# A change to a kernel

A Trainium2 kernel in raw Bass. Each change is traced through the code before it is run; then its result is given, and at the end why.

## The inputs

From the reference program:

~~~python
D_MODEL = 1024
BATCH = 1
SEQ = 2048
DEPTH = 1
DEC_BATCH = 8
DEC_SEQ = 8
PAST_LEN = 4096
PAGE_SIZE = 128
HEAD_DIM = 64
ATTN_WIDTH = D_MODEL // 2
N_HEADS = ATTN_WIDTH // HEAD_DIM
N_KV_HEADS = 2
Q_PER_KV = N_HEADS // N_KV_HEADS
KV_WIDTH = N_KV_HEADS * HEAD_DIM
N_IDX_HEADS = 4
IDX_DIM = 64
TOPK_MAX = 256
Q_BLOCK = 128
ROPE_THETA = 10000.0
SSM_WIDTH = D_MODEL - ATTN_WIDTH
SSM_GROUP = 16
N_SSM_GROUPS = SSM_WIDTH // SSM_GROUP
SSM_STATE = 64
DT_MIN = 1e-3
DT_MAX = 1e-1
D_FF = 4 * D_MODEL
RMS_EPS = 1e-6
NEG = -1e30
OFF_Q = 0
OFF_K = OFF_Q + ATTN_WIDTH
OFF_V = OFF_K + KV_WIDTH
OFF_QI = OFF_V + KV_WIDTH
OFF_KI = OFF_QI + N_IDX_HEADS * IDX_DIM
OFF_WI = OFF_KI + IDX_DIM
OFF_U = OFF_WI + N_IDX_HEADS
IN_WIDTH = OFF_U + SSM_WIDTH
kernel_name = 'hymba_dsa_s5_decoder_step'
~~~

The reference program's inputs, by name, type and shape:

~~~text
x_prompt: float32 [1, 2048, 1024]
x_sample: float32 [8, 8, 1024]
cache_k: float32 [1, 320, 128, 2, 64]
cache_v: float32 [1, 320, 128, 2, 64]
cache_kidx: float32 [1, 320, 128, 64]
state_ssm_re: float32 [1, 8, 32, 64]
state_ssm_im: float32 [1, 8, 32, 64]
page_table: int32 [8, 32]
norm_mix_pre: float32 [1, 1024]
w_in: float32 [1, 1024, 1604]
lambda_re: float32 [1, 32, 64]
lambda_im: float32 [1, 32, 64]
log_dt: float32 [1, 32]
b_re: float32 [1, 32, 64, 16]
b_im: float32 [1, 32, 64, 16]
c_re: float32 [1, 32, 16, 64]
c_im: float32 [1, 32, 16, 64]
d_skip: float32 [1, 512]
w_glu: float32 [1, 512, 512]
b_glu: float32 [1, 512]
w_out: float32 [1, 1024, 1024]
norm_mix_post: float32 [1, 1024]
norm_ffn_pre: float32 [1, 1024]
w_up: float32 [1, 1024, 4096]
w_down: float32 [1, 4096, 1024]
norm_ffn_post: float32 [1, 1024]
~~~

## The kernel

This version passes the check below. Parts that the changes do not touch are left out, as marked.

~~~python
from contextlib import ExitStack
import numpy as np
import concourse.bass as bass
from concourse import mybir
from concourse.alu_op_type import AluOpType as ALU
ACT = mybir.ActivationFunctionType
AX = mybir.AxisListType
F32 = mybir.dt.float32
F32R = mybir.dt.float32r
I32 = mybir.dt.int32
BF16 = mybir.dt.bfloat16
P = 128
D = 1024
KD = D // P
SEQ = 2048
NPT = SEQ // P
NT = NPT + 1
NTOK = NT * P
DECB, DECT = 8, 8
NS = DECB * DECT
PAST = 4096
PAGE = 128
NPAGE = PAST // PAGE
HD = 64
NH, NKV, NIH = 8, 2, 4
# ... lines 26 to 29 left out
G, GC, SS = 32, 16, 64
GP = G // 2
CH = 8
NCH = NTOK // CH
NCP = SEQ // CH
# ... lines 35 to 38 left out
def inverse_root(dve, y, mean, root, tmp, step, done):
    dve.reciprocal(y, root).then_inc(step, 1)
    dve.wait_ge(step, done + 1)
    dve.tensor_tensor(tmp, y, y, ALU.mult).then_inc(step, 1)
    dve.wait_ge(step, done + 2)
    dve.tensor_tensor(tmp, tmp, mean, ALU.mult).then_inc(step, 1)
    dve.wait_ge(step, done + 3)
# ... lines 46 to 55 stand in the diff
        gpre = sb("gpre", [P, KD])
# ... lines 57 to 88 left out
        tr_ok, te_ok = sem("tr_ok"), sem("te_ok")
        copied = sem("copied")
        spent = [*w_ld, w_scaled, w_hi_ok, w_lo_ok, g_ld, *x_ld, sum_ok, rs_mid, rs_ok, mean_ok, root_ok, xhi_ok, xlo_ok,
                 proj_ok, pr_ok, ropeq, ropei, tr_ok, te_ok, copied]
        with nc.Block() as block:
            def store_tile(sp, t):
# ... lines 95 to 98 left out
                sp.dma_start(A[ko][a:a + m, :], qk[0:m, s, 8:10, :]).then_inc(out_ok[s], 16)
                sp.dma_start(A[io][a:a + m, :], qi[0:m, s, 4, :]).then_inc(out_ok[s], 16)
                sp.wait_ge(pr_ok, 4 * t + 4)
                sp.dma_start(A[vo][a:a + m, :], pr[0:m, s, OFF_V:OFF_QI]).then_inc(out_ok[s], 16)
                sp.dma_start(A["u_d"][t * P:(t + 1) * P, :], pr[:, s, OFF_U:IN_W]).then_inc(out_ok[s], 16)
# ... lines 104 to 109 stand in the diff
                sp.dma_start(xT[:, t % 2, :, :], A["xT_all"][t]).then_inc(x_ld[t % 2], 16)
                sp.dma_start(cs[:, t % 2, :], A["rope"][s, :]).then_inc(x_ld[t % 2], 16)
            @block.sync
            def _(sp):
                sp.dma_start(gpre[:], A["g_pre"]).then_inc(g_ld, 16)
                for k in range(KD):
                    if k >= 2:
                        sp.wait_ge(w_lo_ok, k - 1)
                    sp.dma_start(w_raw[:, k % 2, :], A["w_in"][k * P:(k + 1) * P, :]).then_inc(w_ld[k % 2], 16)
                    if k < 2:
                        load_tile(sp, k)
                for t in range(2, NT):
                    sp.wait_ge(xlo_ok, t - 1)
                    sp.wait_ge(sum_ok, t - 1)
                    sp.wait_ge(ropeq, 4 * (t - 1))
# ... lines 125 to 136 stand in the diff
                    act.wait_ge(x_ld[t % 2], 48 * (t // 2 + 1))
# ... lines 138 to 212 left out
                    dve.tensor_copy(R["V"][:, t, :], pr[:, s, OFF_V:OFF_QI])
                    dve.wait_ge(pr_ok, 4 * t + 3)
                    dve.tensor_copy(R["wi"][:, t, :], pr[:, s, OFF_WI:OFF_U]).then_inc(copied, 1)
# ... lines 216 to 221 left out
            def _(pool):
                for t in range(NT):
                    s = t % 2
                    pool.wait_ge(pr_ok, 4 * t + 3)
                    x = pr[:, s, OFF_QI:OFF_WI].rearrange("p (h d) -> p h d", d=HD)
                    cos = cs[:, s, None, 0:HD].to_broadcast([P, 5, HD])
                    sin = cs[:, s, None, HD:2 * HD].to_broadcast([P, 5, HD])
                    if t:
                        pool.wait_ge(ropei, 5 * t)
                    pool.tensor_tensor(t3[:], x, cos, ALU.mult).then_inc(ropei, 1)
                    pool.tensor_tensor(t4[:, :, 0:32], x[:, :, 32:64], sin[:, :, 0:32], ALU.mult).then_inc(ropei, 1)
                    pool.tensor_tensor(t4[:, :, 32:64], x[:, :, 0:32], sin[:, :, 32:64], ALU.mult).then_inc(ropei, 1)
                    pool.wait_ge(ropei, 5 * t + 3)
                    if t >= 2:
                        pool.wait_ge(tr_ok, 2 * (t - 1))
                        pool.wait_ge(out_ok[s], 96 * (t // 2))
                    pool.tensor_tensor(qi[:, s, 0:5], t3[:], t4[:], ALU.add).then_inc(ropei, 1)
                    pool.tensor_tensor(qi[:, s, 5], t3[:, 4], t4[:, 4], ALU.add).then_inc(ropei, 1)
            @block.tensor
            def _(pe):
# ... lines 242 to 277 left out
                for t in range(NT):
                    if t:
                        project(t)
                    if t:
# ... lines 282 to 291 stand in the diff
class Count:
    def __init__(self, eng, sem):
        self.eng, self.sem, self.n = eng, sem, 0
    def up(self, ins):
        ins.then_inc(self.sem, 1)
        self.n += 1
    def wait(self):
        self.eng.wait_ge(self.sem, self.n)
    def step(self, ins):
        self.up(ins)
        self.wait()
def complex_product(dve, c, o_r, o_i, a_r, a_i, b_r, b_i, x, y):
    c.up(dve.tensor_tensor(x, a_r, b_r, ALU.mult))
    c.up(dve.tensor_tensor(y, a_i, b_i, ALU.mult))
    c.wait()
    c.step(dve.tensor_tensor(y, x, y, ALU.subtract))
    c.step(dve.tensor_tensor(x, a_r, b_i, ALU.mult))
    c.step(dve.tensor_tensor(o_i, a_i, b_r, ALU.mult))
# ... lines 310 to 323 stand in the diff
        lamr, lami, ldt = sb("lamr", [P, GP]), sb("lami", [P, GP]), sb("ldt", [P, GP])
        br, bi = sb("br", [P, GP, GC]), sb("bi", [P, GP, GC])
# ... lines 326 to 421 stand in the diff
                act.activation(S(DT), ldt[:], ACT.Exp).then_inc(dt_ok, 1)
                act.wait_ge(decay_in, 1)
                act.activation(S(MAG), S(X), ACT.Exp).then_inc(decay_ok, 1)
                act.wait_ge(angles_ok, 1)
                act.activation(S(SIN), S(RS), ACT.Sin).then_inc(trig_ok, 1)
                act.activation(S(COS), S(RC), ACT.Sin).then_inc(trig_ok, 1)
                full = [0]
                def empty(out, fn, func=ACT.Copy, **kw):
                    i = full[0]
                    full[0] += 1
                    act.wait_ge(bank_full, i + 1)
                    act.activation(out, fn(ps[i % 8]), func, **kw).then_inc(bank_free, 1)
                four = lambda n: lambda b: b[:, :].rearrange("p (g m) -> p g m", g=4)[:, :, 0:n]
                for BT in (BTr, BTi):
                    for q in range(4):
                        empty(BT[:, 4 * q:4 * q + 4, :], four(P))
                for q in range(8):
# ... lines 439 to 467 stand in the diff
                tt = lambda o, a, b, op: c.step(dve.tensor_tensor(o, a, b, op))
# ... lines 469 to 476 stand in the diff
                    ts(S(k), S(TH), 1.0 / (2 * np.pi), turn, ALU.mult, ALU.add)
# ... lines 478 to 501 left out
                tt(S(X), S(AI), lamr[:], ALU.mult)
                tt(S(Y_), S(W_), lami[:], ALU.mult)
# ... lines 504 to 510 stand in the diff
                                    bc(AR), bc(AI), x16, y16)
                dve.tensor_scalar(S(W_), S(AI), -1.0, None, ALU.mult).then_inc(ba_ok, 1)
                dve.wait_ge(ba_ok, 1)
                c.step(dve.tensor_scalar(CAi[:, :, 0, :], CAi[:, :, 0, :], -1.0, None, ALU.mult))
# ... lines 515 to 522 stand in the diff
                    tt(S(X), S(X), S(Y_), ALU.add)
                    ts(S(X), S(X), -0.5, 1.5, ALU.mult, ALU.add)
# ... lines 525 to 535 left out
                while m < P:
                    if m > 1:
# ... lines 538 to 631 stand in the diff
                def bank():
                    i = filled[0]
                    filled[0] += 1
                    if i >= 8:
                        pe.wait_ge(bank_free, i - 7)
                    return ps[i % 8]
                pe.wait_ge(ba_ok, 1)
                for BA in (BAr, BAi):
                    for q in range(4):
                        b = bank()
                        for g in range(4):
# ... lines 643 to 649 stand in the diff
                        for k, (BA, CA) in enumerate(((BAr, CAr), (BAi, CAi))):
                            mm = pe.matmul(b[0:GC, i * P:(i + 1) * P], BA[half(g), g // 2, CH - 1, :],
                                           CA[half(g), g // 2, 0:CH, :], start=k == 0, stop=k == 1)
                    mm.then_inc(bank_full, 1)
                for t, n in enumerate(CT):
                    pe.wait_ge(ur_ok, t + 1)
                    for q in range(8):
                        b = bank()
# ... lines 658 to 709 stand in the diff
    nt = lambda g: 4 + (g == NG - 1)
# ... lines 711 to 722 left out
    SELECT = ((2, 3), (4, 5, 6, 7), (8, 9, 10, 11), (12, 13, 14, 15))
# ... lines 724 to 790 left out
    before = {u: None for u in feed}
# ... lines 792 to 925 left out
    m_d = nc.dram_tensor("m_d", (NPT, P, SEQ), BF16).ap()
    with ExitStack() as ctx:
# ... lines 928 to 933 stand in the diff
        at = [base]
# ... lines 935 to 939 left out
        X = [place_at(f"x_{n}", [P, KD, 512], F32R) for n in ("hi", "lo")]
        H = place_at("h", [P, 8 * 512], F32R)
        DN = place_at("dn", [P, 8 * 512], F32R)
        UP = place_at("up", [P, 4 * D], F32R)
# ... lines 944 to 946 left out
        part = place_at("part", [P, 2, 512])
# ... lines 948 to 1006 left out
        up = lambda c: (UP[:, (c % 2) * D:(c % 2) * D + D], UP[:, (2 + c % 2) * D:(3 + c % 2) * D])
# ... lines 1008 to 1039 left out
        sem = lambda n: ctx.enter_context(nc.semaphore(n + "_b"))
        pst = lambda n, s: ctx.enter_context(nc.psum_tensor(n, s, F32))
        ring = [pst(f"r{i}", [P, 512]) for i in range(RING)]
        sc = [pst(f"sc{i}", [P, 512]) for i in range(2)]
        tr = [pst(f"tr{i}", [P, 512]) for i in range(2)]
# ... lines 1045 to 1047 left out
        hi_ok, lo_ok, ring_full, free_act, free_dve = (sem(x) for x in ("hi_ok", "lo_ok", "ring_full", "free_act", "free_dve"))
# ... lines 1049 to 1054 left out
        x2_st, y_st = [sem(f"x2_st{i}_") for i in range(5)], [sem(f"y_st{i}_") for i in range(5)]
# ... lines 1056 to 1062 left out
        spt_ld, ss_ld, kic_ld, kv_ld = sem("spt_ld"), sem("ss_ld"), [sem(f"kic_ld{i}_") for i in range(3)], [[sem(f"kv_ld{i}_{b}_") for i in range(SLOTS)] for b in range(2)]
        dup_ok, wsel_ok, qiS_ok, sc_ready, rl_ok, wt_full, wt_ok = (sem(x) for x in ("dup_ok", "wsel_ok", "qiS_ok", "sc_ready", "rl_ok", "wt_full", "wt_ok"))
        strial_ok, scount_ok, sprep, ss_full, ss_free, snmx_ok, sprob_ok = (
# ... lines 1066 to 1071 stand in the diff
                eng.wait_ge(free_dve, freed_by[bank_no[key]][1])
            elif key[2] == 0:
                eng.wait_ge(free_act, freed_by[bank_no[key]][1])
# ... lines 1075 to 1104 left out
        with nc.Block() as block:
            @block.sync
            def _(sp):
# ... lines 1108 to 1213 left out
                def attend_step(s, j):
                    if j > 0 and (s, j) in bank_of and bank_of[s, j][1:] == (0, 0):
                        if bank_of[s, j][0] % 4 < 3:
# ... lines 1217 to 1222 stand in the diff
                sp.dma_start(sel[:], A["sel"]).then_inc(ss_ld, 16)
                sp.dma_start(newmask[:], A["newmask"]).then_inc(ss_ld, 16)
                for b in range(DECB):
# ... lines 1226 to 1231 stand in the diff
                sp.dma_start(q16[:], A["q_d"][NPT]).then_inc(ss_ld, 16)
# ... lines 1233 to 1256 left out
            def _(pe):
                def bank(key):
                    n = bank_no[key]
                    if n >= RING:
                        engine, v = freed_by[n - RING]
                        pe.wait_ge(free[engine], v)
                    return ring[n % RING]
# ... lines 1264 to 1438 left out
                def sample_part(u):
# ... lines 1440 to 1449 left out
                        sample_values(*u[1:])
# ... lines 1451 to 1457 stand in the diff
                        index(*u[1:])
# ... lines 1459 to 1740 left out
            def _(dve):
# ... lines 1742 to 1971 left out
                def sample_part(u):
# ... lines 1973 to 2001 left out
                    elif u[0] == "SO" and u[2] == 0:
# ... lines 2003 to 2006 left out
                        for k in range(4):
# ... lines 2008 to 2013 stand in the diff
                    elif u[0] == "S":
# ... lines 2015 to 2019 left out
def hybrid_layer(nc, A):
    A = dict(A)
    A["u_d"] = nc.dram_tensor("u_d", (NTOK, G * GC), F32).ap()
    q_d = nc.dram_tensor("q_d", (NT, P, 4 * P), F32).ap()
    qi_d = nc.dram_tensor("qi_d", (NT, P, 2 * P), F32).ap()
    A["wi_d"] = nc.dram_tensor("wi_d", (NS, NIH), F32).ap()
# ... lines 2026 to 2031 stand in the diff
        ident_ld, stored, fin_st, keys_pool, *out_ok = (ctx.enter_context(nc.semaphore(n)) for n in ("ident_ld", "stored", "fin_st", "keys_pool", "out_ok0", "out_ok1"))
        with nc.Block() as block:
            @block.sync
# ... lines 2035 to 2048 stand in the diff
# ... lines 2049 to 2105 left out
~~~

## The check

Each version is built for the chip and then run in the instruction-level simulator with its race detector on. The run must end, and the outputs must be finite and agree with the reference within bounds. A version can fail by a data race, a semaphore race, a deadlock, NaN or inf, wrong values, a read of memory that it has not written, or a refusal by the build. The simulator fills memory that was never written with NaN and refuses most reads of bytes that still belong to an earlier tile.

## Change 1, to the kernel above

~~~diff
--- before.py
+++ after.py
@@ -46,10 +46,11 @@
     dve.tensor_scalar(tmp, tmp, -0.5, 1.5, ALU.mult, ALU.add).then_inc(step, 1)
     dve.wait_ge(step, done + 4)
     return dve.tensor_tensor(y, y, tmp, ALU.mult)
-def project_inputs(nc, A, R, ident, out_ok, stored):
+def project_inputs(nc, A, ident, out_ok, stored):
     with ExitStack() as ctx:
         sb = lambda n, s, d=F32: ctx.enter_context(nc.sbuf_tensor(n + "_sb1", s, d))
         sem = lambda n: ctx.enter_context(nc.semaphore(n))
+        R = {n: sb(n, s) for n, s in (("kT", [P, NTOK]), ("kiT", [P, NTOK]), ("V", [P, NT, P]), ("wi", [P, NT, NIH]))}
         w_raw = sb("w_raw", [P, 2, IN_W])
         w_hi = sb("w_hi", [P, KD, IN_W], F32R)
         w_lo = sb("w_lo", [P, KD, IN_W], F32R)
@@ -104,6 +105,12 @@
                 sp.wait_ge(te_ok, 4 * t + 4)
                 sp.dma_start(A["q_d"][t], qT[:, s]).then_inc(out_ok[s], 16)
                 sp.dma_start(A["qi_d"][t], qiT[:, s]).then_inc(out_ok[s], 16)
+            def store_keys(sp, a, b):
+                sp.wait_ge(te_ok, 4 * b)
+                sp.wait_ge(copied, b)
+                for n in ("kT", "kiT"):
+                    sp.dma_start(A[n + "_d"][:, a * P:b * P], R[n][:, a * P:b * P]).then_inc(stored, 16)
+                sp.dma_start(A["V_d"][:, a:b], R["V"][:, a:b]).then_inc(stored, 16)
             def load_tile(sp, t):
                 s = slice(t * P, (t + 1) * P)
                 sp.dma_start(x_tok[:, t % 2, :], A["x_all"][s, :]).then_inc(x_ld[t % 2], 16)
@@ -125,12 +132,17 @@
                     sp.wait_ge(ropei, 5 * (t - 1))
                     load_tile(sp, t)
                     store_tile(sp, t - 2)
+                    if t == NT - 2:
+                        store_keys(sp, 0, NT - 3)
                 store_tile(sp, NT - 2)
                 store_tile(sp, NT - 1)
+                store_keys(sp, NT - 3, NT)
+                sp.dma_start(A["wi_all_d"], R["wi"][:]).then_inc(stored, 16)
+                sp.dma_start(A["wi_d"], R["wi"][0:NS, NPT, :]).then_inc(stored, 16)
                 for i in range(2):
                     sp.wait_ge(out_ok[i], 96 * ((NT - i + 1) // 2))
                 sp.dma_start(A["qi_s_d"], qi[0:NS, (NT - 1) % 2]).then_inc(stored, 16)
-                sp.wait_ge(stored, 16)
+                sp.wait_ge(stored, 16 * 9)
             @block.scalar
             def _(act):
                 def square_and_high(t):
@@ -282,10 +294,6 @@
                         turn(t - 1)
                 turn(NT - 1)
         with nc.Block() as block:
-            @block.sync
-            def _(sp):
-                sp.dma_start(A["wi_d"], R["wi"][0:NS, NPT, :]).then_inc(stored, 16)
-                sp.wait_ge(stored, 32)
             @block.gpsimd
             def _(pool):
                 pool.sem_clear(range(min(s.num for s in spent), max(s.num for s in spent) + 1))
@@ -310,14 +318,16 @@
     c.up(dve.tensor_tensor(o_i, o_i, x, ALU.add))
     c.up(dve.tensor_copy(o_r, y))
     c.wait()
-def state_space(nc, A, R, ident, fin_st, keys_pool):
+def state_space(nc, A, ident, fin_st, keys_pool):
     PI2_HI = 6.28125
     PI2_LO = float(2 * np.pi - PI2_HI)
     ROUND = 1.5 * 2.0 ** 23
     NSC = 2 * DECB
-    CT = (P, P, NSC)
-    base = lambda t: 16 + 40 * t
-    U8, W, Y, ZT, GL = 8, 16, 24, 32, 40
+    CT, AT = (P, P, NSC), (0, P, 2 * P)
+    NALL = 2 * P + NSC
+    HG = GP // 2
+    BLOCKS = ((0, 64), (64, 64), (128, 64), (192, 64), (256, NSC))
+    U8, W, Y, GL = 16, 40, 72, 104
     with ExitStack() as ctx:
         sb = lambda n, s, d=F32: ctx.enter_context(nc.sbuf_tensor(n + "_sb2", s, d))
         sem = lambda n: ctx.enter_context(nc.semaphore(n))
@@ -326,96 +336,105 @@
         dsk = sb("dsk", [GC, G])
         bglu = sb("bglu", [P, 4])
         wglu = sb("wglu", [P, 4, 512])
-        U = sb("U", [P, CH, 512])
-        Ur = sb("Ur", [P, G * CH * GC])
-        u8 = sb("u8", [P, G, P])
-        wr, wi = sb("wr", [P, GP, P]), sb("wi_s", [P, GP, P])
-        Hr, Hi = sb("Hr", [P, GP, P + 1]), sb("Hi", [P, GP, P + 1])
-        zT = sb("zT", [P, 4, P, CH])
         Tr, Ti = sb("Tr", [P, GP, P]), sb("Ti", [P, GP, P])
         MT = sb("MT", [P, G, CH * GC])
-        BTr, BTi = sb("BTr", [P, GP, P]), sb("BTi", [P, GP, P])
         CAr, CAi = sb("CAr", [P, GP, CH + 1, GC]), sb("CAi", [P, GP, CH + 1, GC])
-        BAr = Ur[:, 0:GP * P].rearrange("p (g j c) -> p g j c", g=GP, c=GC)
-        BAi = Ur[:, GP * P:2 * GP * P].rearrange("p (g j c) -> p g j c", g=GP, c=GC)
-        KT = zT[:].rearrange("p f n t -> p (f n t)")[0:GC, :].rearrange("p (g m) -> p g m", g=G)
-        Urv = Ur[:].rearrange("p (g j c) -> p g j c", g=G, c=GC)
-        Urj = Ur[:].rearrange("p (g m) -> p g m", g=G)
-        dv = Ur[:].rearrange("p (b g n) -> p b g n", b=2, g=GP)
-        pv = zT[:].rearrange("p f n t -> p (f n t)").rearrange("p (b g n) -> p b g n", b=2, g=GP)
-        so = Ur[:].rearrange("p (f n t) -> p f n t", f=4, t=CH)
-        eyed = wr[0:GC].rearrange("p g n -> p (g n)")[:, 0:G * GC].rearrange("p (g c) -> p g c", g=G)
+        mix = sb("mix", [P, 4 * CH * NALL])
+        u8 = sb("u8", [P, G, NALL])
+        w = sb("w", [P, 2, 2, HG, NALL])
+        H = sb("H", [P, 2, GP, NALL])
         sm = sb("sm", [P, 20, GP])
-        gate = u8[:].rearrange("p g n -> p (g n)")[:, 0:1024].rearrange("p (s n) -> p s n", s=2)
-        h0r, h0i = sb("h0r", [P, GP, NSC]), sb("h0i", [P, GP, NSC])
         pages = sb("pages", [1, DECB * NPAGE], I32)
         fin_p, fin_s = sb("fin_p", [P, 2, GP]), sb("fin_s", [P, 2, GP, DECB])
+        flat = lambda z: z.rearrange("p g n -> p (g n)")
+        U = [flat(MT[:]).rearrange("p (j c) -> p j c", j=CH), flat(H[:, 1])[:, 0:CH * 512].rearrange("p (j c) -> p j c", j=CH)]
+        Ur = mix[:, 0:4096]
+        BTr, BTi = (mix[:, 4096 + 2048 * k:6144 + 2048 * k].rearrange("p (g n) -> p g n", g=GP) for k in range(2))
+        BAr, BAi = (Ur[:, 2048 * k:2048 * k + 2048].rearrange("p (g j c) -> p g j c", g=GP, c=GC) for k in range(2))
+        Urv = Ur.rearrange("p (g j c) -> p g j c", g=G, c=GC)
+        Urj = Ur.rearrange("p (g m) -> p g m", g=G)
+        tmp = Ur.rearrange("p (b g n) -> p b g n", b=4, g=HG)
+        zT = mix[:].rearrange("p (f l n) -> p f l n", f=4, l=CH)
+        YT = w[:].rearrange("p a b g n -> p (a b g) n")
+        so = flat(u8[:]).rearrange("p (f n l) -> p f n l", f=4, l=CH)
+        KT = flat(H[:, 0])[0:GC, 0:G * P].rearrange("p (g m) -> p g m", g=G)
+        x_of, y_of = (lambda m: u8[:, 0:GP, 0:m]), (lambda m: u8[:, GP:G, 0:m])
+        eyed = flat(u8[:])[0:GC, 0:G * GC].rearrange("p (g c) -> p g c", g=G)
+        gate = flat(Tr[:])[:, 0:1024].rearrange("p (s n) -> p s n", s=2)
         ps = [ctx.enter_context(nc.psum_tensor(f"ps{j}", [P, 512], F32)) for j in range(8)]
-        ld, u_ld = sem("ld"), [sem("u_ld0"), sem("u_ld1"), sem("u_ld2")]
+        ld, u_ld, h0_ld = sem("ld"), [sem("u_ld0"), sem("u_ld1"), sem("u_ld2")], sem("h0_ld")
         bank_full, bank_free = sem("bank_full"), sem("bank_free")
         dt_ok, decay_in, angles_ok, decay_ok, trig_ok = (sem(x) for x in ("dt_ok", "decay_in", "angles_ok", "decay_ok", "trig_ok"))
         ba_ok, ca_ok, mt_zero, kt_ok, mt_ok = (sem(x) for x in ("ba_ok", "ca_ok", "mt_zero", "kt_ok", "mt_ok"))
-        tab_ok, h00_ok = sem("tab_ok"), sem("h00_ok")
-        ur_ok, vi_ok, scan_ok, hr_ok, hi_ok, carry_ok = (sem(x) for x in ("ur_ok", "vi_ok", "scan_ok", "hr_ok", "hi_ok", "carry_ok"))
+        tab_ok, ur_ok, h_ok, y_st, z_ld = sem("tab_ok"), sem("ur_ok"), sem("h_ok"), sem("y_st"), sem("z_ld")
         so_ok, so_st, fin_ok = (sem(x) for x in ("so_ok", "so_st", "fin_ok"))
-        dve_own, pool_own, wr_read = sem("dve_own"), sem("pool_own"), sem("wr_read")
-        pages_ld, keys_sp = sem("pages_ld"), sem("keys_sp")
-        spent = [ld, *u_ld, bank_full, bank_free, dt_ok, decay_in, angles_ok, decay_ok, trig_ok, ba_ok, ca_ok, mt_zero, kt_ok, mt_ok, tab_ok,
-                 h00_ok, ur_ok, vi_ok, scan_ok, hr_ok, hi_ok, carry_ok, so_ok, so_st, fin_ok, dve_own, pool_own, wr_read, pages_ld, keys_sp]
-        NLD = 12
-        NGL = (8, 8, 4)
-        ngl = lambda t: sum(NGL[:t])
+        dve_own, pages_ld, keys_sp = sem("dve_own"), sem("pages_ld"), sem("keys_sp")
+        spent = [ld, *u_ld, h0_ld, bank_full, bank_free, dt_ok, decay_in, angles_ok, decay_ok, trig_ok, ba_ok, ca_ok, mt_zero, kt_ok, mt_ok,
+                 tab_ok, ur_ok, h_ok, y_st, z_ld, so_ok, so_st, fin_ok, dve_own, pages_ld, keys_sp]
+        NLD = 10
         DT, MAG, TH, K1, K2, RS, RC, SIN, COS, AR, AI, DEN, CR, CI, X, Y_, W_, R8, PR, PI_ = range(20)
         S = lambda i: sm[:, i, :]
+        half = lambda g: slice((g % 2) * SS, (g % 2) * SS + SS)
         of_bank = lambda q: slice(8 * (q % 4) + q // 4, 8 * (q % 4) + 8, 2)
         with nc.Block() as block:
-            def store_gated(sp, t):
-                sp.wait_ge(so_ok, ngl(t + 1))
-                k = -(-CT[t] * CH // P)
-                for f in range(4):
-                    sp.dma_start(A["so_d"][8 * t:8 * t + k, :, f, :].rearrange("s p q -> p s q"),
-                                 so[:, f, 0:CT[t], :].rearrange("p n t -> p (n t)").rearrange("p (s q) -> p s q", q=P)).then_inc(so_st, 16)
-            def load_inputs(sp, t):
-                n = CT[t]
-                sp.dma_start(U[0:n], A["u_d"][t * P * CH:t * P * CH + n * CH, :].rearrange("(n j) c -> n j c", j=CH)).then_inc(u_ld[t], 16)
             def gather_keys(eng, bs, got):
                 for b in bs:
                     for p in range(NPAGE):
-                        half, q = divmod(p, NPAGE // 2)
+                        part, q = divmod(p, NPAGE // 2)
                         r = eng.value_load(pages[0:1, b * NPAGE + p:b * NPAGE + p + 1], min_val=0, max_val=A["kidxT_pages"].shape[0] - 1)
-                        eng.dma_start(A["kidx_d"][q // 4, HD * half:HD * half + HD, b, (q % 4) * PAGE:(q % 4 + 1) * PAGE],
+                        eng.dma_start(A["kidx_d"][q // 4, HD * part:HD * part + HD, b, (q % 4) * PAGE:(q % 4 + 1) * PAGE],
                                       A["kidxT_pages"][bass.ds(r, 1)].rearrange("o d t -> (o d) t")).then_inc(got, 16)
             @block.sync
             def _(sp):
-                sp.dma_start(pages[:], A["page_table"]).then_inc(pages_ld, 16)
+                def load_inputs(t):
+                    n = CT[t]
+                    sp.dma_start(U[t % 2][0:n], A["u_d"][AT[t] * CH:(AT[t] + n) * CH, :].rearrange("(n j) c -> n j c", j=CH)).then_inc(u_ld[t], 16)
                 for dst, name in ((lamr, "lam_re"), (lami, "lam_im"), (ldt, "log_dt"), (br, "b_re"), (bi, "b_im"),
-                                  (dsk, "d_skip"), (bglu, "b_glu"), (wglu, "w_glu"), (h0r, "h0_re"), (h0i, "h0_im")):
+                                  (dsk, "d_skip"), (bglu, "b_glu"), (wglu, "w_glu")):
                     sp.dma_start(dst[:], A[name]).then_inc(ld, 16)
                 sp.dma_start(CAr[:, :, 0, :], A["c_re"]).then_inc(ld, 16)
                 sp.dma_start(CAi[:, :, 0, :], A["c_im"]).then_inc(ld, 16)
-                load_inputs(sp, 0)
+                sp.dma_start(pages[:], A["page_table"]).then_inc(pages_ld, 16)
+                load_inputs(0)
+                load_inputs(1)
                 sp.wait_ge(pages_ld, 16)
-                gather_keys(sp, (0,), keys_sp)
+                gather_keys(sp, (0, 1), keys_sp)
+                sp.wait_ge(ur_ok, 1)
+                load_inputs(2)
                 sp.wait_ge(kt_ok, 1)
                 sp.wait_ge(mt_zero, 1)
                 for j in range(CH):
                     sp.dma_start(MT[j * GC:(j + 1) * GC, :, j * GC:], KT[:, :, 0:(CH - j) * GC]).then_inc(mt_ok, 16)
-                for t in range(len(CT)):
-                    gather_keys(sp, (1 + t,), keys_sp)
-                    if t:
-                        sp.wait_ge(bank_full, base(t - 1) + ZT)
-                        load_inputs(sp, t)
-                    if t:
-                        store_gated(sp, t - 1)
-                store_gated(sp, 2)
+                sp.wait_ge(mt_ok, 16 * CH)
+                for k, name in ((0, "h0_re"), (1, "h0_im")):
+                    sp.dma_start(H[:, k, :, 2 * P:NALL], A[name]).then_inc(h0_ld, 16)
+                gather_keys(sp, (2, 3), keys_sp)
                 sp.wait_ge(fin_ok, 2)
+                for f in range(4):
+                    sp.wait_ge(bank_free, Y + 8 * f + 8)
+                    sp.dma_start(A["yt_d"][f], YT[:, 8 * f:8 * f + 8, :]).then_inc(y_st, 16)
+                    sp.wait_ge(y_st, 16 * (f + 1))
+                    for q in range(8):
+                        sp.dma_start(zT[GC * q:GC * q + GC, f], A["yt_d"][f, :, q, :].rearrange("(l c) n -> c l n", c=GC)).then_inc(z_ld, 16)
+                for i, (n0, n) in enumerate(BLOCKS):
+                    k = -(-n * CH // P)
+                    for f in range(4):
+                        sp.wait_ge(so_ok, 4 * i + f + 1)
+                        sp.dma_start(A["so_d"][4 * i:4 * i + k, :, f, :].rearrange("s p q -> p s q"),
+                                     so[:, f, n0:n0 + n, :].rearrange("p n l -> p (n l)").rearrange("p (s q) -> p s q", q=P)).then_inc(so_st, 16)
+                sp.wait_ge(fin_ok, 3)
                 for k, name in ((0, "hp_re"), (1, "hp_im")):
                     sp.dma_start(A[name], fin_p[:, k]).then_inc(fin_st, 16)
                 for k, name in ((0, "hs_re"), (1, "hs_im")):
                     sp.dma_start(A[name], fin_s[:, k]).then_inc(fin_st, 16)
                 sp.wait_ge(fin_st, 64)
-                sp.wait_ge(so_st, 16 * (4 + 4 + 4))
+                sp.wait_ge(so_st, 16 * 4 * len(BLOCKS))
                 sp.wait_ge(keys_sp, 16 * 4 * NPAGE)
+            @block.gpsimd
+            def _(pool):
+                pool.wait_ge(pages_ld, 16)
+                gather_keys(pool, (4, 5, 6, 7), keys_pool)
+                pool.wait_ge(keys_pool, 16 * 4 * NPAGE)
             @block.scalar
             def _(act):
                 act.wait_ge(ld, 16 * NLD)
@@ -439,29 +458,20 @@
                     empty(KT[:, of_bank(q), :], lambda b: b[0:GC, :].rearrange("p (g m) -> p g m", g=4))
                 act.wait_ge(tab_ok, 1)
                 for t, n in enumerate(CT):
-                    if t:
-                        act.wait_ge(so_ok, ngl(t))
                     for q in range(8):
-                        empty(u8[:, 4 * q:4 * q + 4, 0:n], four(n))
-                    if t:
-                        act.wait_ge(hr_ok, t)
-                        act.wait_ge(hi_ok, t)
-                    for w in (wr, wi):
-                        for q in range(4):
-                            empty(w[:, 4 * q:4 * q + 4, 0:n], four(n))
-                    for q in range(8):
-                        empty(U[0:n].rearrange("p t (g c) -> p g t c", c=GC)[:, of_bank(q)],
-                              lambda b: b[0:n, :].rearrange("p (g t c) -> p g t c", g=4, c=GC), ACT.Gelu_apprx_tanh)
-                    for q in range(8):
-                        empty(zT[:, :, 0:n, q], four(n))
-                    i = 0
-                    for h in range(NGL[t] // 4):
-                        for f in range(4):
-                            m = min(512, n * CH)
-                            k = ngl(t) + 4 * h + f
-                            if k >= 2:
-                                act.wait_ge(so_ok, k - 1)
-                            empty(gate[:, k % 2, 0:m], lambda b: b[:, 0:m], ACT.Sigmoid, bias=bglu[:, f:f + 1])
+                        empty(u8[:, 4 * q:4 * q + 4, AT[t]:AT[t] + n], four(n))
+                for j in range(GP):
+                    for k in range(2):
+                        empty(w[:, j // HG, k, j % HG, :], lambda b: b[:, 0:NALL])
+                for g in range(G):
+                    act.wait_ge(h_ok, g // (2 * HG) + 1)
+                    empty(YT[:, g, :], lambda b: b[:, 0:NALL], ACT.Gelu_apprx_tanh)
+                for i, (n0, n) in enumerate(BLOCKS):
+                    for f in range(4):
+                        k, m = 4 * i + f, n * CH
+                        if k >= 2:
+                            act.wait_ge(so_ok, k - 1)
+                        empty(gate[:, k % 2, 0:m], lambda b: b[:, 0:m], ACT.Sigmoid, bias=bglu[:, f:f + 1])
             @block.vector
             def _(dve):
                 c = Count(dve, dve_own)
@@ -469,8 +479,6 @@
                 ts = lambda o, a, s1, s2, o1, o2: c.step(dve.tensor_scalar(o, a, s1, s2, o1, o2))
                 dve.wait_ge(dt_ok, 1)
                 dve.wait_ge(ld, 16 * NLD)
-                c.up(dve.memset(MT[:], 0.0))
-                c.wait()
                 dve.tensor_tensor(S(X), lamr[:], S(DT), ALU.mult).then_inc(decay_in, 1)
                 tt(S(TH), lami[:], S(DT), ALU.mult)
                 for k, r, turn in ((K1, RS, 0.0), (K2, RC, 0.25)):
@@ -504,7 +512,7 @@
                 tt(S(X), S(X), S(Y_), ALU.subtract)
                 tt(S(CI), S(X), S(DEN), ALU.mult)
                 bc = lambda i: sm[:, i, :, None].to_broadcast([P, GP, GC])
-                x16, y16 = wr[:, :, 0:GC], wi[:, :, 0:GC]
+                x16, y16 = x_of(GC), y_of(GC)
                 complex_product(dve, c, BAr[:, :, CH - 1, :], BAi[:, :, CH - 1, :], br[:], bi[:], bc(CR), bc(CI), x16, y16)
                 for j in range(CH - 2, -1, -1):
                     complex_product(dve, c, BAr[:, :, j, :], BAi[:, :, j, :], BAr[:, :, j + 1, :], BAi[:, :, j + 1, :],
@@ -515,8 +523,8 @@
                 for l in range(1, CH + 1):
                     complex_product(dve, c, CAr[:, :, l, :], CAi[:, :, l, :], CAr[:, :, l - 1, :], CAi[:, :, l - 1, :],
                                     bc(AR), bc(W_), x16, y16)
-                dve.memset(Hr[:, :, 0:1], 0.0).then_inc(ca_ok, 1)
-                dve.memset(Hi[:, :, 0:1], 0.0).then_inc(h00_ok, 1)
+                dve.memset(sm[:, Y_, 0:1], 0.0).then_inc(ca_ok, 1)
+                dve.wait_ge(ca_ok, 1)
                 def unit(r, i):
                     tt(S(X), r, r, ALU.mult)
                     tt(S(Y_), i, i, ALU.mult)
@@ -538,94 +546,79 @@
                         unit(Tr[:, :, m - 1], Ti[:, :, m - 1])
                     b_r, b_i = (z[:, :, m - 1:m].to_broadcast([P, GP, m]) for z in (Tr, Ti))
                     complex_product(dve, c, Tr[:, :, m:2 * m], Ti[:, :, m:2 * m], Tr[:, :, 0:m], Ti[:, :, 0:m], b_r, b_i,
-                                    wr[:, :, 0:m], wi[:, :, 0:m])
+                                    x_of(m), y_of(m))
                     m *= 2
                 tt(S(AR), S(R8), S(PR), ALU.mult)
                 tt(S(AI), S(R8), S(PI_), ALU.mult)
-                dve.wait_ge(bank_free, 16)
+                dve.wait_ge(bank_free, U8)
                 tt(eyed, ident[0:GC, None, 0:GC].to_broadcast([GC, G, GC]), dsk[:, :, None].to_broadcast([GC, G, GC]), ALU.mult)
                 dve.tensor_tensor(KT[:, :, 0:GC], KT[:, :, 0:GC], eyed, ALU.add).then_inc(kt_ok, 1)
-                dve.memset(gate[:, 0, 0:1], 0.0).then_inc(mt_zero, 1)
                 dve.wait_ge(kt_ok, 1)
-                dve.memset(gate[:, 1, 0:1], 0.0).then_inc(tab_ok, 1)
+                dve.memset(sm[:, X, 0:1], 0.0).then_inc(tab_ok, 1)
                 for t, n in enumerate(CT):
                     dve.wait_ge(u_ld[t], 16)
-                    if t == 0:
-                        dve.wait_ge(bank_full, 16)
-                    else:
-                        dve.wait_ge(so_st, 64 * t)
-                    dve.tensor_copy(Urv[0:n], U[0:n].rearrange("p j (g c) -> p g j c", c=GC)).then_inc(ur_ok, 1)
-                    dve.wait_ge(bank_free, base(t) + W)
-                    a, b = dv[:, 0], dv[:, 1]
-                    if t < 2:
-                        tt(a, Tr[:], wr[:], ALU.mult)
-                        tt(b, Ti[:], wi[:], ALU.mult)
-                        tt(a, a, b, ALU.add)
-                        for part, (w, v, H) in enumerate(((wr, a, Hr), (wi, pv[:, 0], Hi))):
-                            dve.wait_ge(vi_ok if part else wr_read, t + 1)
-                            for g in range(GP):
-                                ins = dve.tensor_tensor_scan(w[:, g, :], sm[:, R8, g:g + 1].to_broadcast([P, P]), v[:, g, :],
-                                                             0.0 if t == 0 else H[:, g, 0:1], ALU.mult, ALU.add)
-                                if part == 0 or g < GP - 1:
-                                    c.up(ins)
-                        ins.then_inc(scan_ok, 1)
-                        dve.wait_ge(scan_ok, t + 1)
-                        tt(a, Tr[:], wr[:], ALU.mult)
-                        tt(b, Ti[:], wi[:], ALU.mult)
-                        if t:
-                            dve.wait_ge(bank_full, base(t - 1) + Y)
-                        dve.tensor_tensor(Hr[:, :, 1:P + 1], a, b, ALU.subtract).then_inc(hr_ok, 1)
-                        dve.wait_ge(hr_ok, t + 1)
-                        dve.wait_ge(hi_ok, t + 1)
+                    dve.wait_ge(bank_full, U8 + 8 * t)
+                    dve.tensor_copy(Urv[0:n], U[t % 2][0:n].rearrange("p j (g c) -> p g j c", c=GC)).then_inc(ur_ok, 1)
+                dve.wait_ge(ur_ok, 3)
+                dve.memset(MT[:], 0.0).then_inc(mt_zero, 1)
+                a, b, d, e = (tmp[:, k] for k in range(4))
+                dve.wait_ge(bank_full, W)
+                dve.wait_ge(mt_ok, 16 * CH)
+                dve.wait_ge(h0_ld, 32)
+                c.up(dve.memset(H[:, :, :, 0:1], 0.0))
+                for v in range(2):
+                    gs = slice(HG * v, HG * v + HG)
+                    dve.wait_ge(bank_free, W + 16 * (v + 1))
+                    tr, ti = Tr[:, gs, :], Ti[:, gs, :]
+                    c.up(dve.tensor_copy(fin_s[:, :, gs], w[:, v, :, :, 2 * P:2 * P + DECB]))
+                    for t in range(2):
+                        wr, wi = (w[:, v, k, :, AT[t]:AT[t] + P] for k in range(2))
+                        c.wait()
+                        c.up(dve.tensor_tensor(a, tr, wr, ALU.mult))
+                        c.up(dve.tensor_tensor(b, ti, wi, ALU.mult))
+                        c.up(dve.tensor_tensor(d, tr, wi, ALU.mult))
+                        c.up(dve.tensor_tensor(e, ti, wr, ALU.mult))
+                        c.wait()
+                        c.up(dve.tensor_tensor(a, a, b, ALU.add))
+                        c.up(dve.tensor_tensor(d, d, e, ALU.subtract))
+                        c.wait()
+                        for k, (z, x) in enumerate(((wr, a), (wi, d))):
+                            for g in range(HG):
+                                first = 0.0 if t == 0 else H[:, k, HG * v + g, P:P + 1]
+                                c.up(dve.tensor_tensor_scan(z[:, g, :], sm[:, R8, HG * v + g:HG * v + g + 1].to_broadcast([P, P]), x[:, g, :],
+                                                            first, ALU.mult, ALU.add))
+                        c.wait()
+                        c.up(dve.tensor_tensor(a, tr, wr, ALU.mult))
+                        c.up(dve.tensor_tensor(b, ti, wi, ALU.mult))
+                        c.up(dve.tensor_tensor(d, tr, wi, ALU.mult))
+                        c.up(dve.tensor_tensor(e, ti, wr, ALU.mult))
+                        c.wait()
+                        m = P if t == 0 else P - 1
+                        h_r, h_i = (H[:, k, gs, AT[t] + 1:AT[t] + 1 + m] for k in range(2))
+                        c.up(dve.tensor_tensor(h_r, a[:, :, 0:m], b[:, :, 0:m], ALU.subtract))
+                        last = dve.tensor_tensor(h_i, d[:, :, 0:m], e[:, :, 0:m], ALU.add)
                         if t == 0:
-                            dve.wait_ge(bank_full, base(t) + Y)
-                            c.up(dve.tensor_copy(Hr[:, :, 0], Hr[:, :, P]))
-                            c.wait()
-                            dve.tensor_copy(Hi[:, :, 0], Hi[:, :, P]).then_inc(carry_ok, 1)
-                            dve.wait_ge(carry_ok, 1)
-                        else:
-                            c.up(dve.tensor_copy(fin_p[:, 0], Hr[:, :, P]))
-                            dve.tensor_copy(fin_p[:, 1], Hi[:, :, P]).then_inc(fin_ok, 1)
-                    else:
-                        b8 = lambda i: sm[:, i, :, None].to_broadcast([P, GP, DECB])
-                        x, y = a[:, :, 0:DECB], b[:, :, 0:DECB]
-                        for k, (p, q, op, w) in enumerate(((AR, AI, ALU.subtract, wr), (AI, AR, ALU.add, wi))):
-                            c.up(dve.tensor_tensor(x, h0r[:, :, 0:DECB], b8(p), ALU.mult))
-                            tt(y, h0i[:, :, 0:DECB], b8(q), ALU.mult)
-                            tt(x, x, y, op)
-                            tt(fin_s[:, k], x, w[:, :, 0:DECB], ALU.add)
-                        dve.memset(dv[:, 0, 0, 0:1], 0.0).then_inc(fin_ok, 1)
-                        dve.wait_ge(fin_ok, 2)
-                    for h in range(NGL[t] // 4):
-                        for f in range(4):
-                            dve.wait_ge(bank_free, base(t) + ZT + 4 * h + f + 1)
-                            k, m = ngl(t) + 4 * h + f, min(512, n * CH) // CH
-                            dve.tensor_tensor(so[:, f, 64 * h:64 * h + m, :], zT[:, f, 64 * h:64 * h + m, :],
-                                              gate[:, k % 2, 0:m * CH].rearrange("p (n t) -> p n t", t=CH), ALU.mult).then_inc(so_ok, 1)
-            @block.gpsimd
-            def _(pool):
-                c = Count(pool, pool_own)
-                pool.wait_ge(pages_ld, 16)
-                for t, n in enumerate(CT):
-                    gather_keys(pool, (4, 5) if t == 0 else (5 + t,), keys_pool)
-                    if t == 2:
-                        pool.wait_ge(keys_pool, 16 * 4 * NPAGE)
-                        break
-                    pool.wait_ge(bank_free, base(t) + W)
-                    pool.wait_ge(mt_ok, 16 * CH)
-                    a, b = pv[:, 0], pv[:, 1]
-                    pool.tensor_tensor(b, Ti[:], wr[:], ALU.mult).then_inc(wr_read, 1)
-                    c.up(pool.tensor_tensor(a, Tr[:], wi[:], ALU.mult))
-                    pool.wait_ge(wr_read, t + 1)
-                    c.wait()
-                    pool.tensor_tensor(a, a, b, ALU.subtract).then_inc(vi_ok, 1)
-                    pool.wait_ge(scan_ok, t + 1)
-                    c.up(pool.tensor_tensor(a, Tr[:], wi[:], ALU.mult))
-                    c.up(pool.tensor_tensor(b, Ti[:], wr[:], ALU.mult))
-                    c.wait()
-                    if t:
-                        pool.wait_ge(bank_full, base(t - 1) + Y)
-                    pool.tensor_tensor(Hi[:, :, 1:P + 1], a, b, ALU.add).then_inc(hi_ok, 1)
+                            c.up(last)
+                            continue
+                        last.then_inc(h_ok, 1)
+                        c.up(dve.tensor_tensor(fin_p[:, 0, gs], a[:, :, m], b[:, :, m], ALU.subtract))
+                        dve.tensor_tensor(fin_p[:, 1, gs], d[:, :, m], e[:, :, m], ALU.add).then_inc(fin_ok, 1)
+                        dve.wait_ge(fin_ok, v + 1)
+                b8 = lambda i: sm[:, i, :, None].to_broadcast([P, GP, DECB])
+                h0r, h0i = (H[:, k, :, 2 * P:2 * P + DECB] for k in range(2))
+                x, y = (flat(Ti[:])[:, GP * DECB * k:GP * DECB * (k + 1)].rearrange("p (g n) -> p g n", g=GP) for k in range(2))
+                for k, (p, q, op) in enumerate(((AR, AI, ALU.subtract), (AI, AR, ALU.add))):
+                    c.up(dve.tensor_tensor(x, h0r, b8(p), ALU.mult))
+                    tt(y, h0i, b8(q), ALU.mult)
+                    tt(x, x, y, op)
+                    tt(fin_s[:, k], fin_s[:, k], x, ALU.add)
+                dve.memset(sm[:, Y_, 0:1], 0.0).then_inc(fin_ok, 1)
+                for i, (n0, n) in enumerate(BLOCKS):
+                    for f in range(4):
+                        k, m = 4 * i + f, n * CH
+                        dve.wait_ge(bank_free, GL + k + 1)
+                        dve.tensor_tensor(so[:, f, n0:n0 + n, :].rearrange("p n l -> p l n"), zT[:, f, :, n0:n0 + n],
+                                          gate[:, k % 2, 0:m].rearrange("p (l n) -> p l n", l=CH), ALU.mult).then_inc(so_ok, 1)
             @block.tensor
             def _(pe):
                 filled = [0]
@@ -643,7 +636,6 @@
                             mm = pe.transpose(b[:, g * P:(g + 1) * P], BA[:, 4 * q + g].rearrange("p j c -> p (j c)"), ident[:])
                         mm.then_inc(bank_full, 1)
                 pe.wait_ge(ca_ok, 1)
-                half = lambda g: slice((g % 2) * SS, (g % 2) * SS + SS)
                 for q in range(8):
                     b = bank()
                     for i, g in enumerate(range(*of_bank(q).indices(G))):
@@ -658,52 +650,37 @@
                         for g in range(4):
                             mm = pe.transpose(b[:, g * P:g * P + n], Urj[0:n, 4 * q + g, :], ident[0:n, 0:n])
                         mm.then_inc(bank_full, 1)
-                    pe.wait_ge(bank_free, base(t) + U8)
+                pe.wait_ge(bank_free, W)
+                for j in range(GP):
                     for BT in (BTr, BTi):
-                        for q in range(4):
-                            b = bank()
-                            for g in range(8 * q, 8 * q + 8):
-                                k = (g // 2) % 4
-                                mm = pe.matmul(b[half(g), k * P:k * P + n], BT[:, g // 2, half(g)], u8[:, g, 0:n],
-                                               start=True, stop=True)
-                            mm.then_inc(bank_full, 1)
-                    if t == 0:
-                        pe.wait_ge(mt_ok, 16 * CH)
-                        pe.wait_ge(h00_ok, 1)
-                    if t == 1:
-                        pe.wait_ge(carry_ok, 1)
-                    if t < 2:
-                        pe.wait_ge(hr_ok, t + 1)
-                        pe.wait_ge(hi_ok, t + 1)
-                    h_r, h_i = (Hr, Hi) if t < 2 else (h0r, h0i)
-                    for q in range(8):
                         b = bank()
-                        for i, g in enumerate(range(*of_bank(q).indices(G))):
-                            o = b[0:n, i * P:(i + 1) * P]
-                            pe.matmul(o, u8[:, g, 0:n], MT[:, g, :], start=True, stop=False)
-                            pe.matmul(o, h_r[half(g), g // 2, 0:n], CAr[half(g), g // 2, 1:CH + 1, :], start=False, stop=False)
-                            mm = pe.matmul(o, h_i[half(g), g // 2, 0:n], CAi[half(g), g // 2, 1:CH + 1, :], start=False, stop=True)
+                        for g in (2 * j, 2 * j + 1):
+                            mm = pe.matmul(b[half(g), 0:NALL], BT[:, j, half(g)], u8[:, g, :], start=True, stop=True)
                         mm.then_inc(bank_full, 1)
-                    pe.wait_ge(bank_free, base(t) + Y)
-                    for q in range(8):
+                pe.wait_ge(mt_ok, 16 * CH)
+                for q in range(G // 4):
+                    out = []
+                    for g in range(4 * q, 4 * q + 4):
+                        out.append(bank()[:, 0:NALL])
+                        pe.matmul(out[-1], MT[:, g, :], u8[:, g, :], start=True, stop=False)
+                    pe.wait_ge(h_ok, q // 4 + 1)
+                    for g in range(4 * q, 4 * q + 4):
+                        o = out[g - 4 * q]
+                        pe.matmul(o, CAr[half(g), g // 2, 1:CH + 1, :].rearrange("p l c -> p (l c)"), H[half(g), 0, g // 2, :], start=False, stop=False)
+                        pe.matmul(o, CAi[half(g), g // 2, 1:CH + 1, :].rearrange("p l c -> p (l c)"), H[half(g), 1, g // 2, :],
+                                  start=False, stop=True).then_inc(bank_full, 1)
+                pe.wait_ge(z_ld, 16 * G)
+                for i, (n0, n) in enumerate(BLOCKS):
+                    for f in range(4):
                         b = bank()
-                        for f in range(4):
-                            mm = pe.transpose(b[:, f * P:f * P + n], U[0:n, q, f * P:(f + 1) * P], ident[0:n, 0:n])
+                        for k in range(4):
+                            mm = pe.matmul(b[:, 0:n * CH], wglu[:, k, f * P:(f + 1) * P], zT[:, k, :, n0:n0 + n], start=k == 0, stop=k == 3)
                         mm.then_inc(bank_full, 1)
-                    pe.wait_ge(bank_free, base(t) + ZT)
-                    for h in range(NGL[t] // 4):
-                        m = min(512, n * CH)
-                        for f in range(4):
-                            b = bank()
-                            for k in range(4):
-                                mm = pe.matmul(b[:, 0:m], wglu[:, k, f * P:(f + 1) * P],
-                                               zT[:, k, 64 * h:64 * h + m // CH, :], start=k == 0, stop=k == 3)
-                            mm.then_inc(bank_full, 1)
         with nc.Block() as block:
             @block.gpsimd
             def _(pool):
                 pool.sem_clear(range(min(s.num for s in spent), max(s.num for s in spent) + 1))
-def blend(nc, A, R, ident):
+def blend(nc, A, ident):
     NG, NU, KQ = 4, DFF // P, 2
     ND = NU // KQ
     RING = 3
@@ -928,6 +905,8 @@
         KB = 1024
         SIDE = 50 * KB
         MAIN = 128 * KB
+        R = {n: ctx.enter_context(nc.sbuf_tensor(n + "_sb", s, F32)) for n, s in (
+            ("kT", [P, NTOK]), ("kiT", [P, NTOK]), ("V", [P, NT, P]), ("wi", [P, NT, NIH]))}
         base = nc.sbuf_base
         base += -base % 64
         ctx.enter_context(nc.sbuf_tensor("arena", [P, (SIDE + MAIN + 2048 + 64) // 4], F32))
@@ -1066,6 +1045,7 @@
             sem(x) for x in ("strial_ok", "scount_ok", "sprep", "ss_full", "ss_free", "snmx_ok", "sprob_ok"))
         smask_ok = sem("smask_ok")
         st_full, st_free, sv_ok, so2_ok, aTs_ok, aTs_st = (sem(x) for x in ("st_full", "st_free", "sv_ok", "so2_ok", "aTs_ok", "aTs_st"))
+        ki_ld, kv_res = sem("ki_ld"), sem("kv_res")
         wait = lambda eng, s, v: eng.wait_ge(s, v) if v > 0 else None
         def summed(eng, key):
             if sum_by[key] == "dve":
@@ -1217,6 +1197,8 @@
                             load_query(bank_of[s, j][0] + 1)
                     if tile_at(s, j - 5) is not None:
                         store_output(tile_at(s, j - 5))
+                sp.dma_start(R["kiT"][:], A["kiT_d"]).then_inc(ki_ld, 16)
+                sp.dma_start(R["wi"][:], A["wi_all_d"]).then_inc(ki_ld, 16)
                 load_index_keys(sp, 0)
                 sp.dma_start(qid[:, :, 0, :], A["qi_s_d"][:, 0:NIH, :]).then_inc(dup_ok, 16)
                 sp.dma_start(qid[:, :, 1, :], A["qi_s_d"][:, 0:NIH, :]).then_inc(dup_ok, 16)
@@ -1226,6 +1208,8 @@
                     sp.dma_start(wcol[32 * (b % 4):32 * (b % 4) + 32, b // 4:b // 4 + 1],
                                  A["wi_d"][b * DECT:(b + 1) * DECT, :].rearrange("t (h o) -> h t o", o=1),
                                  allow_slow_non_contiguous=True).then_inc(ss_ld, 16)
+                sp.dma_start(R["kT"][:], A["kT_d"]).then_inc(kv_res, 16)
+                sp.dma_start(R["V"][:], A["V_d"]).then_inc(kv_res, 16)
                 load_index_keys(sp, 1)
                 load_index_keys(sp, 2)
                 sp.dma_start(spt[:], A["page_table"]).then_inc(spt_ld, 16)
@@ -1451,7 +1435,10 @@
                     elif u[0] == "SO" and u[2] == 1:
                         pe.wait_ge(so2_ok, 8 * (u[1] + 1))
                         pe.transpose(ring[0][:, 0:P], o2[:].rearrange("p k d -> p (k d)"), ident[:]).then_inc(st_full, 1)
+                pe.wait_ge(ki_ld, 32)
                 for u in plan:
+                    if u == ("AB", 0):
+                        pe.wait_ge(kv_res, 32)
                     if u[0] in SAMPLE:
                         sample_part(u)
                     elif u[0] == "S":
@@ -2008,6 +1995,7 @@
                             rows, n = slice(32 * k, 32 * k + 32), k % 2
                             for z in range(2):
                                 dve.tensor_scalar(o2[rows, z, :], ring[2][rows, HD * n:HD * n + HD], srinv[rows, :], None, ALU.mult).then_inc(so2_ok, 1)
+                dve.wait_ge(ki_ld, 32)
                 for u in plan:
                     if u[0] in SAMPLE:
                         sample_part(u)
@@ -2026,6 +2014,9 @@
     A["a_d"] = nc.dram_tensor("a_d", (NT, P, 4, P), F32).ap()
     A["so_d"] = nc.dram_tensor("so_d", (NT, P, 4, P), F32).ap()
     A["kidx_d"] = nc.dram_tensor("kidx_d", (PAST // 1024, P, DECB, 512), F32).ap()
+    for n, shape in (("kT", (P, NTOK)), ("kiT", (P, NTOK)), ("V", (P, NT, P)), ("wi_all", (P, NT, NIH))):
+        A[n + "_d"] = nc.dram_tensor(n + "_d", shape, F32).ap()
+    A["yt_d"] = nc.dram_tensor("yt_d", (4, P, 8, NCP + 2 * DECB), F32).ap()
     A["qi_s_d"] = nc.dram_tensor("qi_s_d", (NS, NIH + 2, HD), F32).ap()
     with ExitStack() as ctx:
         ident = ctx.enter_context(nc.sbuf_tensor("ident_sb", [P, P], F32))
@@ -2035,14 +2026,11 @@
             def _(sp):
                 sp.dma_start(ident[:], A["ident"]).then_inc(ident_ld, 16)
                 sp.wait_ge(ident_ld, 16)
-        with ExitStack() as keep:
-            R = {name: keep.enter_context(nc.sbuf_tensor(name + "_sb", shape, F32)) for name, shape in (
-                ("kT", [P, NTOK]), ("kiT", [P, NTOK]), ("V", [P, NT, P]), ("wi", [P, NT, NIH]))}
-            project_inputs(nc, {**A, "q_d": q_d, "qi_d": qi_d}, R, ident, out_ok, stored)
-            A["q_d"] = q_d.rearrange("t p (a q) -> t p a q", a=4)
-            A["qi_d"] = qi_d.rearrange("t p (a q) -> t p a q", a=2)
-            state_space(nc, A, R, ident, fin_st, keys_pool)
-            blend(nc, A, R, ident)
+        project_inputs(nc, {**A, "q_d": q_d, "qi_d": qi_d}, ident, out_ok, stored)
+        A["q_d"] = q_d.rearrange("t p (a q) -> t p a q", a=4)
+        A["qi_d"] = qi_d.rearrange("t p (a q) -> t p a q", a=2)
+        state_space(nc, A, ident, fin_st, keys_pool)
+        blend(nc, A, ident)
 _OUTS = {"y_p": (SEQ, D), "y_s": (NS, D), "k_p": (SEQ, NKV * HD), "v_p": (SEQ, NKV * HD), "ki_p": (SEQ, HD),
          "hp_re": (P, GP), "hp_im": (P, GP), "k_s": (NS, NKV * HD), "v_s": (NS, NKV * HD), "ki_s": (NS, HD),
          "hs_re": (P, GP, DECB), "hs_im": (P, GP, DECB)}
~~~

### Trace

1. The hunks, in order.
   - `project_inputs`: `R` is now local; `store_keys` writes kT, kiT and V to DRAM; `stored` goes to 16*9; the second block loses its sync part.
   - `state_space` constants: `NALL`=272, `HG`=8, `BLOCKS`, `U8/W/Y/GL`=16/40/72/104.
   - Buffers: `mix`, `u8`, `w` and `H` carry many overlays; `NLD`=10; new semaphores `h0_ld, h_ok, y_st, z_ld`.
   - Sync, pool, scalar, vector and tensor programs are rewritten; pool keeps only the gathers.
   - `blend`: a local `R`, loaded under `ki_ld` and `kv_res`, with waits on PE and DVE. `hybrid_layer`: new DRAM tensors.

2. `stored`. `store_keys` runs twice with three DMAs each, then `wi_all_d`, `wi_d` and `qi_s_d`: 6+2+1 = 9, equal to `16 * 9`. Only the full total is waited on. At t=15 the first call covers tiles 0..13: `te_ok` 56 (as `store_tile(13)` needs) and `copied` 14. Could it hang? Tile 13 needs no load issued after that point. The last call asks 68 and 17, the full counts of 17 tiles. The V copy carries no increment, but the wi copy behind it on VectorE does; the Trainium skill calls that queue strict FIFO. The lines that evacuate kT and kiT are left out; `te_ok` counts four per tile.

3. SBUF space in `state_space`, bytes per partition: small inputs 192+2048+128+16, `wglu` 8192, `Tr/Ti` 16384, `MT` 16384, `CAr/CAi` 18432, four buffers of 34816 = 139264, `sm` 1280, `pages` 1024, finals 1152, ident 512. The total is 205008 against about 208 KiB usable, as the Trainium skill's SBUF page gives. About 7.8 KiB remains; it fits.

4. Overlay bounds. `mix` has 8704 floats: Ur 0:4096, BT 4096:8192. `H[:, 0]` has 4352, enough for KT's 4096, and `H[:, 1]` for the second U. `flat(u8)` is 8704 = 4·272·8 for `so`. `YT` is w as 32×272. All inside.

5. Can a U load be hit by the table work? U[0] lies in MT, whose initial memset is removed; U[1] lies in `H[:, 1]`, KT in `H[:, 0]`. `load_inputs(2)` follows `ur_ok` 1, when U[0] has been copied. DVE's Ur copies wait `bank_full` 16, 24, 32: 8 BT plus 8 KT banks first (BA's last read), then eight banks of transposes per tile. `memset(MT)` follows `ur_ok` 3, so the third load has landed. SP then issues the MT DMAs after `kt_ok` and `mt_zero`. No cycle: `kt_ok` precedes `ur_ok` 1 on DVE.

6. H reuse. The h0 loads go to columns 256:272 after `mt_ok` 128, so KT has been read; `mt_zero` already implies U[1] was copied. DVE waits `mt_ok` and `h0_ld` 32 before clearing column 0. State writes: t=0 covers 1..128, t=1 with m=127 covers 129..255. Together with 0 and 256..271, every column read by `H[half(g), 0, g // 2, :]` has a writer.

7. u8 and scratch. `x_of`, `y_of` and `eyed` lie in u8. ACT writes u8 after `tab_ok`, which follows the DVE wait on `kt_ok`; `eyed` has been read. PE starts w after `bank_free` 40 = 16+24, with all 272 columns filled.

8. Scan by hand. v=0 waits `bank_free` 56, v=1 waits 72; two banks per j give exactly these. `tmp` lies in Ur, whose last transpose is `bank_full` 40, waited. Rotation: a = tr·wr+ti·wi and d = tr·wi−ti·wr, as in the old DVE and pool pair; `c.wait()` separates each stage, including the in-place scan of wr and wi. For t=1 `first` reads column 128, whose `last` was counted by `c.up` and met at the next `c.wait()`. Is h_r covered by `h_ok`, which rides on h_i? VectorE's FIFO order puts h_r first. The following `wait_ge(fin_ok, v + 1)` closes d, e before v=1 rewrites them.

9. fin values. `fin_s[:, :, gs]` copies w columns 256:264 before ACT reuses w; `fin_p` uses index 127, the state after chunk 255. The sample update adds AR·h0r−AI·h0i and AI·h0r+AR·h0i, with scratch in Ti, no longer needed. `fin_ok` ends at 3, as SP waits.

10. Y phase. Each of 32 groups takes a bank, index 72..103; four are open at once in four different banks, so one `start=True` cannot clear another's bits (has_written is per bank and quadrant in the Trainium skill's PSUM page). Index 100 needs `bank_free` 93, group 20, already emitted. PE waits `h_ok` 1 for g 0..15 and 2 after; neither depends on those banks. Output rows are (l c), columns n: MT, CAr and CAi as stationary with u8 and H moving give the old product transposed. In the w phase, two matmuls share a bank on separate 64-row halves, which are disjoint quadrants.

11. YT over w: ACT writes 0..15 after `h_ok` 1, when w[:, 0] is finished, and 16..31 after 2. SP waits `fin_ok` 2 and `bank_free` Y+8f+8 = 80..104, stores, waits `y_st`, then loads zT into mix. Tmp and BT are finished by then. `z_ld` reaches 32·16 = 512 = 16·G. Row 16q+c for group 8f+q matches the feature order.

12. GLU. Blocks of 64 give 512 columns, one bank; the last is 128. Gate lies in Tr, last read before `fin_ok` 2. ACT waits `so_ok` k−1 for two slots; DVE waits GL+k+1. Gate order is (l n), zT is [l, n], and `so` is written through a permuted view. `so` over u8 starts after the last u8 matmul. `so_d` rows are 4i..4i+3, then row 16; `so_st` is 320.

13. Counts and names: `ld` 8+2 = 10; keys 4·32 DMAs on each queue. `spent` names every new semaphore. `half` is function-wide and the gather uses `part`.

14. `blend`. SP issues kiT and wi first; PE and DVE wait `ki_ld` 32 before the plan. kT and V wait only at `("AB", 0)`. Does a sample unit or another engine read kT or V earlier? Those lines, and the plan, are left out. No printed line shows such a read. The kT load comes before `load_index_keys(sp, 1)`, so PE's wait is not behind a later ring slot.

15. Weighing: every printed overlay, count and order closes. The riskiest new access is PE's read of the reloaded kT and V, closed by `pe.wait_ge(kv_res, 32)` provided AB 0 is their first reader; next is zT over mix, closed by `fin_ok` 2. The forecast is a pass, with some doubt over the unseen readers.

Verdict before the run: it passes the check (chance of passing: 77 in 100).

### Result

The version passed the check.

## Why change 1 passed

A near version failed with a data race:

~~~text
RaceCondition: Single-core race (core 0)
WRITE(mix_sb2) without proper synchronization with prior op READ(mix_sb2) which is DVE instruction #639, but this WRITE is only synchronized with DVE instructions through #638. The current op is SDMA packets on HWDGE queue of SP (qSPDynamicHW) engines 0,1,2,3,4,5,6,7,8,9,10,11,12,13,14,15 (#325 on engine 0).
Prior Instruction I-8117 : DVE TensorTensor out=[dt.float32@fin_p_sb2_set+8:[[32, 128], [1, 8]]] in=[dt.float32@mix_sb2_set+127:[[8704, 128], [128, 8]], dt.float32@mix_sb2_set+1151:[[8704, 128], [128, 8]]] op=AluOpType.subtract  update:S[dve_own]++1
[cut]
~~~

From that version to this one:

~~~diff
--- before.py
+++ after.py
@@ -410,5 +410,5 @@
                     sp.dma_start(H[:, k, :, 2 * P:NALL], A[name]).then_inc(h0_ld, 16)
                 gather_keys(sp, (2, 3), keys_sp)
-                sp.wait_ge(h_ok, 2)
+                sp.wait_ge(fin_ok, 2)
                 for f in range(4):
                     sp.wait_ge(bank_free, Y + 8 * f + 8)
~~~

`zT` and `tmp` overlay each other in `mix`. SP's loads into `zT[GC * q:GC * q + GC, f]` overwrite the floats from which DVE still takes the final states. Slice f=0 covers floats 0 to 2175: all of `a` and `b`, and the start of `d`.

In the scan loop `last.then_inc(h_ok, 1)` comes before both `fin_p` instructions. So `h_ok` 2 says H is written, not that `tmp` has been read. The `bank_free` and `y_st` waits add nothing: PE and ACT depend on DVE only through `h_ok` there.

The near version waited `h_ok` 2. Its message names the SP write to `mix_sb2` against DVE #639, ordered only through #638. #639 is `fin_p[:, 0, gs]` for v=1: output offset 8, inputs at 127 (`a`, column 127) and 1151 (`b`, column 127).

The passing `sp.wait_ge(fin_ok, 2)` is raised by the `fin_p[:, 1, gs]` instruction, the last reader of `tmp`, issued after #639 on VectorE, whose queue the Trainium skill calls strict FIFO. The deciding rule, from code and message: when a DMA load reuses scratch bytes of another engine's compute loop, the DMA's wait must cover that loop's last reader of the overlaid bytes. A chip run of the near version: not run.

The trace in hindsight. The forecast was right. Step 11 decided it: SP waits `fin_ok` 2 before loading `zT` into `mix`, "Tmp and BT are finished by then". Step 15 named that access only second, behind kT and V, and no step remarked that `h_ok` 2 would be too early, although step 8 placed `h_ok` on h_i and `fin_ok` after it. Recounted: 205008 bytes, about 7800 to spare; bank index 72 to 103; `z_ld` 512; `so_st` 320.

Step 14 rested on the left-out plan and readers of kT and V; the pass settles that doubt for the simulator. Step 2 rested on left-out kT and kiT copies, likewise settled.

To carry over. When a DMA load reuses scratch bytes of a compute loop, find the last instruction that reads the scratch and check that the DMA's wait covers that instruction, not only an earlier one that announces the loop's main result.
